# A change to a kernel

A Trainium2 kernel in raw Bass. Each change is traced through the code before it is run; then its result is given, and at the end why.

## The inputs

From the reference program:

~~~python
D_MODEL = 1024
BATCH = 1
SEQ = 256
DEPTH = 2
D_CONV_A = 512
CONV_A_WIDTH = 3
D_CONV_B = 512
CONV_B_WIDTH = 31
N_HEADS = 16
HEAD_DIM = 64
D_ATTN = N_HEADS * HEAD_DIM
BLOCK_Q = 128
N_GROUPS = 4
EXPERTS_PER_GROUP = 8
N_EXPERTS = N_GROUPS * EXPERTS_PER_GROUP
TOP_K = 2
D_EXPERT = 512
ROW_CHUNK = 256
LN_EPS = 1e-5
DEEPNORM_ALPHA = (2 * DEPTH) ** 0.25
DEEPNORM_BETA = (8 * DEPTH) ** -0.25
N_EVEN = (DEPTH + 1) // 2
N_ODD = DEPTH // 2
D_IN_EVEN = 3 * D_CONV_A + 2 * D_CONV_B
D_MIX_EVEN = D_CONV_A + D_CONV_B
RMS_EPS = 1e-6
ROPE_THETA = 500000.0
SSD_HEAD_DIM = 64
SSD_D_INNER = D_MODEL
SSD_HEADS = SSD_D_INNER // SSD_HEAD_DIM
SSD_GROUPS = 4
SSD_D_STATE = 128
SSD_CONV = 4
SSD_CHUNK = 256
SSD_CONV_DIM = SSD_D_INNER + 2 * SSD_GROUPS * SSD_D_STATE
DIL_PAIRS = ((128, 1), (512, 4), (2048, 16))
DIL_HEAD_DIM = 64
DIL_HEADS_PER_GROUP = 8
DIL_HEADS = DIL_HEADS_PER_GROUP * len(DIL_PAIRS)
DIL_QKV = DIL_HEADS * DIL_HEAD_DIM
MOBA_HEAD_DIM = 64
def setup_inputs(seed=0):
    out = dict(first_inputs(seed))
    for name, value in second_inputs(seed + 1).items():
        if name != "x":
            out[name + "_2"] = value
    return out
def setup_inputs(seed=0):
    import zlib
    import numpy as np
    out = dict(_drawn_inputs(seed))
    spreads = {}
    factors = {'even_conv_b_bias': 3.97,
     'even_norm_b_b': 7.411,
     'router_group_b': 8.0,
     'router_expert_b': 6.291,
     'even_conv_b_2': 6.188,
     'even_q_norm_2': 8.0,
     'even_k_norm_2': 8.0,
     'odd_norm_w_2': 5.751,
     'odd_q_norm_2': 8.0,
     'odd_k_norm_2': 8.0}
    for name, (base, spread) in spreads.items():
        noise = np.random.default_rng([zlib.crc32(name.encode()), seed]).standard_normal(out[name].shape)
        drawn = base * np.exp(spread * noise) if base else spread * noise
        out[name] = jnp.asarray(drawn.astype(out[name].dtype))
    for name, factor in factors.items():
        out[name] = (out[name] * factor).astype(out[name].dtype)
    return out
~~~

## The kernel

This version passes the check below. Parts that the changes do not touch are left out, as marked.

~~~python
from contextlib import ExitStack
import numpy as np
import concourse.bass as bass
from concourse import mybir
F32 = mybir.dt.float32
I32 = mybir.dt.int32
ALU = mybir.AluOpType
ACT = mybir.ActivationFunctionType
AX = mybir.AxisListType.X
P = 128
TOK = 256
D = 1024
KT = D // P
ALPHA = 4 ** 0.25
LN_EPS, RMS_EPS = 1e-5, 1e-6
NEG = -1e30
EXPERTS, GROUPS, PER_GROUP = 32, 4, 8
QUAD = 4
# ... lines 19 to 24 stand in the diff
SB_PAIRS = SB_HEADS // 2
SSD_HEADS = 16
CONV_A, CONV_B = 3, 31
DIAG_TAPS = 7
VECTOR_TAPS = CONV_B - DIAG_TAPS
# ... lines 30 to 36 left out
STAGE_CHUNKS = [7, QUAD_CHUNKS * QUADS, 8, QUAD_CHUNKS * QUADS, 19, 10]
BASE = [sum(STAGE_CHUNKS[:n]) for n in range(len(STAGE_CHUNKS))]
CONV, MOE0, STICK, MOE1, SSD, MOBA = range(6)
TURNS = ["x0", "x1", "x2", "x3", "h4", "qk0", "y4", "qk1", "qk2", "h5", "qk3", "qk4"]
TURN = {name: n for n, name in enumerate(TURNS)}
def layout(items):
    at, out = 0, {}
# ... lines 44 to 57 left out
def constants():
# ... lines 59 to 61 left out
    def put(name, value, at=0):
        a, b = CONST[name]
        value = np.asarray(value, np.float32)
        c[:, a + at:a + at + value.shape[-1]] = value
    put("ident", row == col)
    put("alpha", (row == col) * np.float32(ALPHA))
    put("upto", row <= col)
    put("ones", np.ones((P, P)))
# ... lines 70 to 76 stand in the diff
        out = []
        for t, s in ((0, 0), (1, 0), (1, 1)):
# ... lines 79 to 96 left out
def build(nc, a, out, first=0, last=5):
# ... lines 98 to 100 left out
    turn = {n: k for k, n in enumerate(turns)}
    base, at = {}, 0
    for n in on:
        base[n] = at
# ... lines 105 to 109 left out
    with ctx:
# ... lines 111 to 113 left out
        def sem(name):
            if name not in sems:
                sems[name] = ctx.enter_context(nc.semaphore(name))
            return sems[name]
# ... lines 118 to 125 left out
        ps = ctx.enter_context(nc.psum_tensor("ps", [P, 8, 512], F32))
        def bank(b):
            return ps[:, b, :]
        def C(name):
            return con[:, CONST[name][0]:CONST[name][1]]
# ... lines 131 to 140 left out
        ident, ones = C("ident"), C("ones")
        x = x_w[:, :].rearrange("p (t c) -> p t c", t=2)
        xT = xT_w.rearrange("p (k t) -> p k t", k=KT)
        lnr = ln_w.rearrange("p (r c) -> p r c", r=2)
# ... lines 145 to 151 left out
        mv = sm(4, "p (t s) -> p t s", t=2)
        rstd = sm(2, "p (t s) -> p t s", t=2)
        lg = sm(72, "p (t n) -> p t n", t=2)
        gm = sm(2, "p (t n) -> p t n", t=2)
        ge = sm(8, "p (t n) -> p t n", t=2)
        gate = sm(2, "p (t n) -> p t n", t=2)
        g1h = sm(8, "p (t n) -> p t n", t=2)
        tie4 = sm(8, "p (t n) -> p t n", t=2)
        picked = sm(64, "p (t g j) -> p t g j", t=2, g=4)
        el = sm(16, "p (t n) -> p t n", t=2)
        tie8 = sm(16, "p (t n) -> p t n", t=2)
        top = sm(4, "p (n t o) -> p n t o", n=2, t=2)
# ... lines 164 to 168 left out
        s32 = sm(64, "p (t n) -> p t n", t=2)
        wt32 = sm(64, "p (t n) -> p t n", t=2)
        rankm = sm(72, "p (t n) -> p t n", t=2)
        cnt_f = sm(1)
        ge_m = sm(8, "p (t n) -> p t n", t=2)
        gap, gidx = sm(2), sm(2)
        cnt_i = sb("cnt_i", 1, I32)
        root_w = sb("root_w", 3 * TOK)
        x_in = sem("x_in")
        const_in = sem("const_in")
        ln_in = sem("ln_in")
        w_in = [sem(f"w_in{s}") for s in range(RING)]
        chunk_done = sem("chunk_done")
        transposed = sem("transposed")
        moved_T = sem("moved_T")
        x_ready = [sem(f"x_ready{t}") for t in range(2)]
        tile_out = sem("tile_out")
# ... lines 186 to 189 left out
        def wait_x(eng, stage, tiles=(0, 1)):
            for t in tiles:
                if stage == first:
                    eng.wait_ge(x_in, 32)
                else:
                    eng.wait_ge(x_ready[t], stage - first)
        def out_no(stage):
            return sum(n not in (MOE0, MOE1) for n in on if n <= stage)
# ... lines 198 to 200 left out
            def add(self, ins):
                ins.then_inc(self.sem, 1)
                self.n += 1
# ... lines 204 to 208 left out
            def run(self, ins):
                self.add(ins)
                self.settle()
# ... lines 212 to 222 left out
        r = Region()
        pick = r(2 * P, "p (t e s) -> p t e s", t=2, e=QUAD)
# ... lines 225 to 230 stand in the diff
        extra = [w.rearrange("p (k n) -> p k n", k=4) for w in extra_words]
        pick_w = root_w[:, 0:2 * P].rearrange("p (t e s) -> p t e s", t=2, e=QUAD)
        back = root_w[:, 2 * P:2 * P + TOK]
# ... lines 234 to 254 left out
        def sq_words(n):
            at = 0 if n == 0 and SSD in on else 4096
            return arena[:, at:at + D]
        def rope_words(n):
            at = D + (0 if n == 0 and SSD in on else 4096)
# ... lines 260 to 271 left out
        at_h = at_qk
# ... lines 273 to 281 left out
        def layer_no(stage):
            return sum(s in on for s in (MOE0, MOE1) if s <= stage)
# ... lines 284 to 295 left out
        def _(sp):
            sp.dma_start(con[:, 0:P], a["constants"][:, 0:P]).then_inc(x_in, 16)
            sp.dma_start(x, a["x"][0].rearrange("(t p) c -> p t c", p=P)).then_inc(x_in, 16)
            def load(g, src):
                if seq[g] >= RING:
                    sp.wait_ge(chunk_done, in_ring[seq[g] - RING] + 1)
                sp.dma_start(slots[slot(g)], src).then_inc(w_in[slot(g)], 16)
# ... lines 303 to 306 left out
            def experts(stage, layer):
                b0 = base[stage]
                for j in range(QUAD_CHUNKS):
                    if j not in EXTRA:
# ... lines 311 to 318 stand in the diff
                        .then_inc(sem("m_spare_in" if j == SPARE else "m_extra_in"), 16)
                for j in range(QUAD_CHUNKS):
                    load(b0 + QUAD_CHUNKS + j, expert_chunk(layer, 1, j))
                with sp.Fori(2, QUADS) as i:
                    for j in range(QUAD_CHUNKS):
                        b = slot(b0 + QUAD_CHUNKS + j)
                        sp.wait_ge(chunk_done, i * QUAD_CHUNKS + (b0 + j - RING + 1))
                        sp.dma_start(slots[b], expert_chunk(layer, i, j))\
                            .then_inc(w_in[b], 16)
                sp.wait_ge(sem("m_counted"), layer + 1)
                n = sp.value_load(cnt_i[0:1, :], min_val=0, max_val=TOK)
                more_chunk = sem(f"m{layer}_more_chunk")
                with sp.If(n > SLOTS):
                    sp.wait_ge(chunk_done, b0 + QUAD_CHUNKS * QUADS)
                    with sp.Fori(0, ROUNDS - 1) as rnd:
                        with sp.If(n - rnd * SLOTS > SLOTS):
                            with sp.Fori(0, QUADS) as i:
                                for j in range(QUAD_CHUNKS):
                                    if j % RING == 0:
                                        sp.wait_ge(more_chunk, rnd * (QUAD_CHUNKS * QUADS)
# ... lines 339 to 360 left out
        def _(pool):
            step = Steps(pool, "pool_step")
            def rotate(grp, gains):
                mul = ALU.mult
                for w in range(2):
# ... lines 366 to 384 left out
                    x1, x2 = qk[:, :, :, 0:8], qk[:, :, :, 8:16]
                    cos, sin = (C(n).rearrange("p (t j) -> p t j", t=2).unsqueeze(2)
                                .broadcast_to([P, 2, 8, 8]) for n in ("cos", "sin"))
                    part = rope_words(grp)
# ... lines 389 to 396 left out
            for n, stage in enumerate(on):
                if stage <= MOE1:
                    kind = "ffn" if stage % 2 else "mix"
                    if n:
                        for t in range(2):
                            pool.wait_ge(x_ready[t], n)
                    if kind == "ffn":
                        pool.wait_ge(chunk_done, base[stage] + SPARE + 1)
                    for k, v in enumerate((a[f"ln_{kind}_g"], a[f"ln_{kind}_b"])):
                        pool.dma_start(lnr[:, k, :], v[stage // 2:stage // 2 + 1, :]
                                       .broadcast_to([P, D])).then_inc(ln_in, 16)
                if stage == STICK:
                    for pr in range(SB_PAIRS):
                        sp = sk_sp[:, pr % 2]
                        pool.wait_ge(sem("sk_sp"), pr + 1)
# ... lines 412 to 423 stand in the diff
                    pool.wait_ge(sem("ss_y_taken"), 1)
                    for t in range(2):
                        pool.tensor_tensor(ss_y[:, t], ss_y[:, t], ss_z[:, t], ALU.mult)\
# ... lines 427 to 429 left out
                    pool.tensor_tensor(y4, y4, ss_ss.unsqueeze(2).broadcast_to([P, 8, 256]),
                                       ALU.mult).then_inc(sem("ss_y"), 1)
                    rotate(1, gains)
                    rotate(2, gains)
                if stage == MOBA:
                    rotate(g_no(3), gains)
# ... lines 436 to 453 stand in the diff
                for m in range(4):
                    o = ps[:, b0 + m // 2, (m % 2) * TOK:(m % 2 + 1) * TOK]
                    for k in range(KT):
                        ins = pe.matmul(o, w[:, k, m * P:(m + 1) * P], xT[:, k, :],
                                        start=(k == 0), stop=(k == KT - 1))
                ins.then_inc(chunk_done, 1)
            def tokens(g, b0):
# ... lines 461 to 466 left out
                ins.then_inc(chunk_done, 1)
# ... lines 468 to 472 left out
            def output_tile(g0, n_chunks, mixT, scale, c, t, seeded=False):
# ... lines 474 to 485 left out
                if t == 1:
                    ins.then_inc(chunk_done, 1)
                elif c == n_chunks - 1:
                    ins.then_inc(tile_out, 1)
            def output(g0, n_chunks, mixT, scale, first_chunk=0, before=lambda c, t: None):
                for c in range(first_chunk, n_chunks):
                    for t in range(2):
                        before(c, t)
# ... lines 494 to 500 stand in the diff
                pe.wait_ge(const_in, 32)
# ... lines 502 to 509 left out
                for m in range(4):
                    o = ps[:, 6 + m // 2, (m % 2) * TOK:(m % 2 + 1) * TOK]
                    for k in range(DIAG_TAPS):
                        at = VECTOR_TAPS + k
# ... lines 514 to 532 left out
            def moe_round(tag, rnd, chunk, arrived, peeled, place):
                def s(name):
                    return sem(f"{tag}_{name}")
                def gather(half):
                    for k in range(4):
                        for t in range(2):
                            kk = 4 * half + k
                            ins = pe.matmul(ps[:, 6 + half, k * P:(k + 1) * P],
                                            x[:, t, kk * P:(kk + 1) * P],
                                            pick[:, t].rearrange("p e s -> p (e s)"),
                                            start=(t == 0), stop=(t == 1))
# ... lines 544 to 557 stand in the diff
                                for q in range(QUAD):
                                    ins = pe.matmul(
                                        ps[q * SLOTS:(q + 1) * SLOTS, 4 + e % 2, 0:TOK]
# ... lines 561 to 566 left out
                            ins.then_inc(chunk, 1)
                    def turn_hidden(e):
# ... lines 569 to 575 stand in the diff
                            turn_hidden(e - 1)
                    pe.wait_ge(s("weighted"), i + (n2 + 1))
                    pe.wait_ge(s("hidden_turned"), i * QUAD + (n2 * QUAD + QUAD - 1))
                    for t in range(2):
                        ins = pe.transpose(ps[:, 4, t * P:(t + 1) * P],
# ... lines 581 to 590 stand in the diff
                        w = chunk_at(2 * QUAD + k)
                        for n in range(2):
                            for e in range(QUAD):
# ... lines 594 to 598 left out
                        ins.then_inc(chunk, 1)
                    pe.wait_ge(s("yg_moved"), i * 2 + (n2 * 2 + 2))
                    pe.wait_ge(s("back_moved"), i + (n2 + 1))
                    for t in range(2):
                        for n in range(2):
# ... lines 604 to 631 stand in the diff
                        g = b0 + QUAD_CHUNKS + j
                        eng.wait_ge(w_in[slot(g)], i * (16 * QUAD_CHUNKS // RING)
                                    + 16 * (seq[g] // RING + 1 - QUAD_CHUNKS // RING))
                    elif j in EXTRA:
                        if j == EXTRA[0]:
                            eng.wait_ge(sem("m_extra_in"), 16 * (len(EXTRA) - 1) * (layer + 1))
                        elif j == SPARE:
                            eng.wait_ge(sem("m_spare_in"), 16 * (layer + 1))
                    else:
                        arrive(eng, b0 + j)
# ... lines 642 to 644 left out
                pe.wait_ge(sem("m_counted"), layer + 1)
                n = pe.value_load(cnt_i[0:1, :], min_val=0, max_val=TOK)
                with pe.If(n > SLOTS):
                    pe.sem_inc(sem(f"m{layer}_more_chunk"), 1)
                    with pe.Fori(0, ROUNDS - 1) as rnd:
                        with pe.If(n - rnd * SLOTS > SLOTS):
                            def more(eng, i, j):
                                if j % RING == 0:
                                    eng.wait_ge(sem(f"m{layer}_more_in"),
                                                rnd * (16 * QUAD_CHUNKS * QUADS)
                                                + i * (16 * QUAD_CHUNKS) + 16 * (j + RING))
                            moe_round(f"m{layer}_more", rnd, sem(f"m{layer}_more_chunk"), more,
                                      None, lambda j: slot4[j % RING])
# ... lines 658 to 664 stand in the diff
                pe.wait_ge(sem("sk_taken"), 1)
                tokens(g + 2, 4)
                units = [(c, part) for c in (3, 4, 5) for part in range(2)]
                def fill():
                    c, part = units.pop(0)
# ... lines 670 to 779 left out
            def attention(grp, ahead, extra=None):
# ... lines 781 to 838 left out
                mix(3)
# ... lines 840 to 846 stand in the diff
                    for k in range(KT):
                        ins = pe.matmul(ps[:, 0, t * 16:(t + 1) * 16], xT[:, k, t * P:(t + 1) * P],
                                        dw[:, k, :], start=(k == 0), stop=(k == KT - 1))
# ... lines 850 to 918 left out
                def before(c, t):
# ... lines 920 to 928 left out
                    elif (c, t) == (2, 0):
                        pe.wait_ge(sem("at_mixT"), 1)
                output(g + 16, 3, mixT12, None, before=before)
# ... lines 932 to 938 stand in the diff
                        half(kind, g + n, part, 4 + 2 * (n % 2))
                no = 1 if SSD in on else 0
                attention(g_no(3), [(kind, g + 4 + n) for n, kind in enumerate("qkv")])
                def first_weights():
                    pe.wait_ge(sem("at_weighed"), no + 1)
# ... lines 944 to 946 left out
                pe.wait_ge(sem("at_weighed"), no + 2)
                pe.wait_ge(sem("at_pT_moved"), 8 * (g_no(4) + 1))
                weights_T(1, 4)
                pe.wait_ge(sem("at_mixT"), no + 1)
                def before(c, t):
                    if (c, t) == (1, 0):
                        pe.wait_ge(sem("at_mixT"), no + 2)
# ... lines 954 to 961 left out
        def _(act):
            step = Steps(act, "act_step")
            roots = [0]
            def roots_table():
# ... lines 966 to 973 stand in the diff
                                   bank(b).rearrange("p (k c) -> p k c", k=4), ACT.Copy,
# ... lines 975 to 985 stand in the diff
            def conv_mixers():
                g = base[CONV]
                move_T("x0", xT)
                act.wait_ge(const_in, 32)
                taps = Q("conv_b")
                for m in range(4):
                    for k in range(DIAG_TAPS):
                        at = m * CONV_B + VECTOR_TAPS + k
                        act.activation(cv_diag[:, m, k, :], ident, ACT.Copy,
                                       scale=taps[:, at:at + 1]).then_inc(sem("cv_diag"), 1)
# ... lines 996 to 999 left out
                act.activation(cv_a.rearrange("p (b m) t -> p b (m t)", b=2), two_banks(4),
                               ACT.Copy).then_inc(sem("cv_a_out"), 1)
# ... lines 1002 to 1005 left out
                for m in range(4):
                    act.activation(cv_mixT[:, 4 + m, :], cv_g[:, m, :], ACT.Silu,
# ... lines 1008 to 1015 stand in the diff
                n1, n2 = rnd * (QUADS + 1), rnd * QUADS
# ... lines 1017 to 1024 stand in the diff
                        act.activation(hidT[:, e, :], ps[:, 4 + e % 2, 0:P],
                                       ACT.Copy).then_inc(s("hidden_turned"), 1)
                    for e in range(QUAD):
                        act.wait_ge(chunk, i * QUAD_CHUNKS + (first_chunk + 2 * e + 2))
                        act.activation(sg[:, e % 2, :], ps[:, 4 + e % 2, 0:P],
                                       ACT.Silu).then_inc(s("silu"), 1)
                        if e:
# ... lines 1032 to 1043 stand in the diff
                act.activation(dexp[:, :, 0], gap, ACT.Exp).then_inc(sem("exp_out"), 1)
                silu_table()
                moe_round("m", layer, chunk_done, base[stage])
                act.wait_ge(sem("m_counted"), layer + 1)
                n = act.value_load(cnt_i[0:1, :], min_val=0, max_val=TOK)
                with act.If(n > SLOTS):
                    with act.Fori(0, ROUNDS - 1) as rnd:
                        with act.If(n - rnd * SLOTS > SLOTS):
# ... lines 1052 to 1058 stand in the diff
                def take(c):
                    done(g + c)
                    kind, half = c % 3, c // 3
# ... lines 1062 to 1081 left out
                for n in range(SB_PAIRS + 2):
                    if n < SB_PAIRS:
                        act.wait_ge(sem("sk_az"), n + 1)
                        step.run(act.activation(sk_l[:, n % 2], sk_l[:, n % 2], ACT.Exp,
                                                scale=-1.0))
# ... lines 1087 to 1096 left out
                        take(3 + n // 2)
                    if n >= 2:
# ... lines 1099 to 1106 stand in the diff
                    if grp or kind == "k":
                        act.wait_ge(sem("head_v"), 2 * grp + (kind == "k"))
                    act.activation(sq_words(grp).rearrange("p (t c) -> p t c", t=2), two_banks(b),
# ... lines 1110 to 1254 left out
        def _(dve):
            step = Steps(dve, "dve_step")
            mul, add, sub, eq = ALU.mult, ALU.add, ALU.subtract, ALU.is_equal
            roots = [0]
            def two_banks(b):
                return ps[:, b:b + 2, :]
            def move_T(name, dst, banks=None, column=None):
                if banks is None:
                    banks = (1, 3) if name[0] == "q" else (2, 3)
                for b in banks:
                    kk = b % 2
                    dve.wait_ge(transposed, 4 * turn[name] + b + 1)
                    o = dst[:, 4 * kk:4 * kk + 4, (b // 2) * P:(b // 2 + 1) * P]
                    i = bank(b).rearrange("p (k c) -> p k c", k=4)
                    if column is None:
                        ins = dve.tensor_copy(o, i)
                    else:
# ... lines 1272 to 1323 stand in the diff
                        if k:
                            step.settle_but(3)
# ... lines 1326 to 1377 left out
            def first_max(values, n, rev, vmax, one):
                tie = (tie4 if n == 4 else tie8)
                rv = rev.unsqueeze(1).broadcast_to([P, 2, n])
                step.run(dve.tensor_reduce(vmax, values, AX, ALU.max))
                step.run(dve.tensor_tensor(tie, values, vmax.unsqueeze(2).broadcast_to([P, 2, n]),
                                           eq))
# ... lines 1384 to 1404 stand in the diff
                    dve.tensor_tensor(pick_w, pick, wt, mul).then_inc(s("weighted"), 1)
                    dve.wait_ge(s("weighted"), i + (n2 + 1))
                    choose(bass.ds(i * QUAD + QUAD, QUAD))
                    for e in range(QUAD):
                        dve.wait_ge(s("silu"), i * QUAD + (n2 * QUAD + e + 1))
                        if e >= 2:
                            dve.wait_ge(s("turning"), i * QUAD + (n2 * QUAD + e - 1))
# ... lines 1412 to 1431 stand in the diff
                step.run(dve.tensor_reduce(el, picked.rearrange("p t g j -> p t j g"), AX, add))
# ... lines 1433 to 1440 stand in the diff
                    return dve.tensor_tensor(o.rearrange("p t (g j) -> p t g j", g=4),
# ... lines 1442 to 1450 stand in the diff
                step.run(dve.reciprocal(w12[:, 0, :, 0], w12[:, 1, :, 0]))
                step.run(dve.tensor_tensor(w12[:, 1, :, 0], w12[:, 0, :, 0], dexp[:, :, 0], mul))
                step.run(dve.tensor_tensor(w8, one_hot[:, 0], w12[:, 0].broadcast_to([P, 2, 8]),
                                           mul))
                step.run(dve.tensor_tensor(tie8, one_hot[:, 1], w12[:, 1].broadcast_to([P, 2, 8]),
# ... lines 1456 to 1474 stand in the diff
                        with dve.If(n - rnd * SLOTS > SLOTS):
# ... lines 1476 to 1485 stand in the diff
                move_T("x2", xT)
# ... lines 1487 to 1765 left out
    def put(name, value):
        p[:, PARAM[name][0]:PARAM[name][1]] = value.reshape(P, -1)
# ... lines 1768 to 1807 left out
~~~

## The check

Each version is built for the chip and then run in the instruction-level simulator with its race detector on. The run must end, and the outputs must be finite and agree with the reference within bounds. A version can fail by a data race, a semaphore race, a deadlock, NaN or inf, wrong values, a read of memory that it has not written, or a refusal by the build. The simulator fills memory that was never written with NaN and refuses most reads of bytes that still belong to an earlier tile.

## Change 1, to the kernel above

~~~diff
--- before.py
+++ after.py
@@ -19,6 +19,7 @@
 QUADS = EXPERTS // QUAD
 SLOTS = P // QUAD
 ROUNDS = TOK // SLOTS
+SEAT = 16384.0
 FFN = 512
 QUAD_CHUNKS = 3 * QUAD
 SB_HEADS = 16
@@ -70,7 +71,7 @@
     put("before", row < col)
     put("from_on", row >= col)
     put("mean", np.full((P, P), 1.0 / 512))
-    put("iota", np.broadcast_to(np.arange(SLOTS), (P, SLOTS)))
+    put("iota", np.broadcast_to(SEAT + np.arange(SLOTS), (P, SLOTS)))
     put("rev8", np.broadcast_to(8 - np.arange(8), (P, 8)))
     put("rev4", np.broadcast_to(4 - np.arange(4), (P, 4)))
     def blocks(valid, keys_first):
@@ -225,6 +226,7 @@
         xg = r(KT * P, "p (k s) -> p k s", k=KT)
         sg = r(2 * P, "p (b c) -> p b c", b=2)
         hid = r(2 * P, "p (b c) -> p b c", b=2)
+        lgT = hid.rearrange("p b c -> p (b c)")
         hidT = r(QUAD * P, "p (e c) -> p e c", e=QUAD)
         yg = r(D)
         extra_words = [r(SLOT_WORDS) if j != SPARE else spare_w[:, :] for j in EXTRA]
@@ -311,8 +313,7 @@
                         load(b0 + j, expert_chunk(layer, 0, j))
                         continue
                     if j == EXTRA[0] and stage != first:
-                        for t in range(2):
-                            sp.wait_ge(x_ready[t], stage - first)
+                        sp.wait_ge(chunk_done, b0)
                     if j == SPARE:
                         sp.wait_ge(sem("logits"), layer_no(stage))
                     sp.dma_start(extra_words[j - EXTRA[0]], expert_chunk(layer, 0, j))\
@@ -412,12 +413,6 @@
                         pool.tensor_tensor(sp, sp, C("stick_mul").unsqueeze(1)
                                            .broadcast_to([P, 2, HEAD_COLS]), ALU.mult)\
                             .then_inc(sem("sk_spm"), 1)
-                if stage in (MOE0, MOE1):
-                    pool.wait_ge(ln_in, 32 * (n + 1))
-                    pool.wait_ge(sem("normed"), layer_no(stage))
-                    step.run(pool.tensor_tensor(x[:, 0], x[:, 0], lnr[:, 0, :], ALU.mult))
-                    pool.tensor_tensor(x[:, 0], x[:, 0], lnr[:, 1, :], ALU.add)\
-                        .then_inc(x_ready[0], 1)
                 gains = Q("qk4") if stage == SSD else Q("qk5")
                 if stage == SSD:
                     rotate(0, gains)
@@ -436,18 +431,24 @@
                     rotate(g_no(4), gains)
         @block.tensor
         def _(pe):
-            def transposes(name, src, ready=lambda t: None):
-                for b in range(4):
+            def transposes(name, src, ready=lambda t, kk: None, tiles=(0, 1)):
+                for b in range(2 * tiles[0], 2 * tiles[-1] + 2):
                     t, kk = b // 2, b % 2
-                    if kk == 0:
-                        ready(t)
+                    ready(t, kk)
                     for j in range(4):
                         k = 4 * kk + j
                         ins = pe.transpose(bank(b)[:, j * P:(j + 1) * P],
                                            src[:, t, k * P:(k + 1) * P], ident)
                     ins.then_inc(transposed, 1)
-            def wait_T(name):
-                pe.wait_ge(moved_T, 4 * (turn[name] + 1))
+            def wait_T(name, n=4):
+                pe.wait_ge(moved_T, 4 * turn[name] + n)
+            def normed(stage):
+                def ready(t, kk):
+                    if kk == 0 and stage != first:
+                        pe.wait_ge(sem("x_half"), 2 * (stage - first - 1) + t + 1)
+                    elif stage != first or kk == 0:
+                        wait_x(pe, stage, (t,))
+                return ready
             def channels(g, b0):
                 arrive(pe, g)
                 w = slot8[slot(g)]
@@ -494,7 +495,7 @@
                         output_tile(g0, n_chunks, mixT, scale, c, t)
             def conv_mixers():
                 g = base[CONV]
-                transposes("x0", x, lambda t: wait_x(pe, CONV, (t,)))
+                transposes("x0", x, lambda t, kk: wait_x(pe, CONV, (t,)))
                 wait_T("x0")
                 channels(g, 4)
                 channels(g + 1, 6)
@@ -544,14 +545,16 @@
                     ins.then_inc(s("gathered"), 1)
                 n1, n2 = rnd * (QUADS + 1), rnd * QUADS
                 pe.wait_ge(s("picked"), n1 + 1)
+                gather(0)
                 gather(1)
-                gather(0)
                 def quad(i, chunk_at):
                     def up(e):
                         if e >= 2:
                             pe.wait_ge(s("hidden_turned"), i * QUAD + (n2 * QUAD + e - 1))
                         for half in range(2):
                             j = 2 * e + half
+                            if e == 0:
+                                pe.wait_ge(s("xg_high" if half else "xg_low"), i + (n1 + 1))
                             arrived(pe, i, j)
                             w = chunk_at(j)
                             for k in range(4):
@@ -569,7 +572,6 @@
                         pe.wait_ge(s("hidden"), i * QUAD + (n2 * QUAD + e + 1))
                         pe.transpose(ps[:, 4 + e % 2, 0:P], hid[:, e % 2, :],
                                      ident).then_inc(s("turning"), 1)
-                    pe.wait_ge(s("xg_moved"), i * 2 + (n1 * 2 + 2))
                     for e in range(QUAD):
                         up(e)
                         if e:
@@ -581,10 +583,11 @@
                                            pick_w[:, t].rearrange("p e s -> p (e s)"), ident)
                     ins.then_inc(s("turned"), 1)
                     pe.wait_ge(s("picked"), i + (n1 + 2))
+                    gather(0)
                     gather(1)
-                    gather(0)
                     turn_hidden(QUAD - 1)
-                    pe.wait_ge(s("xg_moved"), i * 2 + (n1 * 2 + 4))
+                    pe.wait_ge(s("xg_low"), i + (n1 + 2))
+                    pe.wait_ge(s("xg_high"), i + (n1 + 2))
                     pe.wait_ge(s("hidden_turned"), i * QUAD + (n2 * QUAD + QUAD))
                     for k in range(4):
                         arrived(pe, i, 2 * QUAD + k)
@@ -604,28 +607,41 @@
                             ins = pe.matmul(bank(2 * t + n), back[:, t * P:(t + 1) * P],
                                             yg[:, n * 512:(n + 1) * 512], start=False,
                                             stop=False, skip_group_check=True)
-                    ins.then_inc(s("scattered"), 1)
+                        ins.then_inc(s("scattered"), 1)
                 if peeled:
                     quad(0, peeled)
                 with pe.Fori(1 if peeled else 0, QUADS) as i:
                     quad(i, place)
             def experts(stage, layer):
-                transposes(f"x{stage}", x, lambda t: wait_x(pe, stage, (t,)))
-                wait_T(f"x{stage}")
+                no, name = layer_no(stage), f"x{stage}"
                 rw = Q("router_w").rearrange("p (l k n) -> p l k n", l=2, k=KT)
-                for t in range(2):
+                def router(t):
                     for k in range(KT):
-                        ins = pe.matmul(ps[:, 4, t * 36:(t + 1) * 36], xT[:, k, t * P:(t + 1) * P],
-                                        rw[:, layer, k, :], start=(k == 0), stop=(k == KT - 1))
-                ins.then_inc(sem("logits"), 1)
+                        ins = pe.matmul(ps[0:36, 6, t * P:(t + 1) * P], rw[:, layer, k, :],
+                                        xT[:, k, t * P:(t + 1) * P],
+                                        start=(k == 0), stop=(k == KT - 1))
+                    ins.then_inc(sem("routed"), 1)
+                def logits(t):
+                    pe.wait_ge(sem("lgT_moved"), 2 * (no - 1) + t + 1)
+                    return pe.transpose(ps[:, 4, t * 36:(t + 1) * 36],
+                                        lgT[0:36, t * P:(t + 1) * P], ident[0:36, 0:36])
+                transposes(name, x, normed(stage), (0,))
+                wait_T(name, 2)
+                router(0)
+                transposes(name, x, normed(stage), (1,))
+                logits(0)
+                wait_T(name)
+                router(1)
+                logits(1).then_inc(sem("logits"), 1)
                 residual(C("alpha"))
-                pe.wait_ge(sem("chosen"), layer_no(stage))
+                pe.wait_ge(sem("chosen"), no)
                 pe.matmul(ps[:, 5, 0:32], C("before"), s32[:, 0, :], start=True, stop=True)
                 pe.matmul(ps[:, 5, 32:64], ones, s32[:, 0, :], start=True, stop=False)
-                pe.matmul(ps[:, 5, 32:64], C("before"), s32[:, 1, :], start=False, stop=True)
+                pe.matmul(ps[:, 5, 32:64], C("before"), s32[:, 1, :], start=False, stop=True)\
+                    .then_inc(sem("ranked"), 1)
                 pe.matmul(ps[:, 5, 64:96], ones, s32[:, 0, :], start=True, stop=False)
                 pe.matmul(ps[:, 5, 64:96], ones, s32[:, 1, :], start=False, stop=True)\
-                    .then_inc(sem("ranked"), 1)
+                    .then_inc(sem("totalled"), 1)
                 b0 = base[stage]
                 def arrived(eng, i, j):
                     if not isinstance(i, int):
@@ -658,7 +674,7 @@
                     pe.sem_inc(sem(f"m{layer}_more_over"), 1)
             def stick_breaking():
                 g = base[STICK]
-                transposes("x2", x, lambda t: wait_x(pe, STICK, (t,)))
+                transposes("x2", x, normed(STICK))
                 wait_T("x2")
                 channels(g, 4)
                 channels(g + 1, 6)
@@ -840,7 +856,7 @@
                 fill()
             def ssd_dilated():
                 g = base[SSD]
-                transposes("h4", at_h, lambda t: pe.wait_ge(sem(f"h_ready{t}"), 1))
+                transposes("h4", at_h, lambda t, kk: pe.wait_ge(sem(f"h_ready{t}"), 1))
                 wait_T("h4")
                 dw = Q("dt_w").rearrange("p (k n) -> p k n", k=KT)
                 for t in range(2):
@@ -932,7 +948,8 @@
             def block_attention():
                 g = base[MOBA]
                 transposes("h5", at_h,
-                           lambda t: pe.wait_ge(sem(f"h_ready{t}"), 2 if first <= SSD else 1))
+                           lambda t, kk: pe.wait_ge(sem(f"h_ready{t}"),
+                                                    2 if first <= SSD else 1))
                 wait_T("h5")
                 for n, kind in enumerate(("q", "k", "v", "gate")):
                     for part in range(2):
@@ -966,8 +983,8 @@
                 act.preload_act_table_set("natural_log_exp_and_others")
             def silu_table():
                 act.preload_act_table_set("silu_and_others")
-            def move_T(name, dst, scale=1.0):
-                for b in (0, 2) if name[0] == "q" else (0, 1):
+            def move_T(name, dst, scale=1.0, banks=None):
+                for b in banks or ((0, 2) if name[0] == "q" else (0, 1)):
                     act.wait_ge(transposed, 4 * turn[name] + b + 1)
                     kk = b % 2
                     act.activation(dst[:, 4 * kk:4 * kk + 4, (b // 2) * P:(b // 2 + 1) * P],
@@ -975,11 +992,11 @@
                                    scale=scale).then_inc(moved_T, 1)
             def done(g):
                 act.wait_ge(chunk_done, g + 1)
-            def root(n):
+            def root(n, at=0):
                 roots[0] += 1
                 act.wait_ge(sem("squares"), roots[0])
-                y = root_w[:, TOK:TOK + n]
-                step.run(act.activation(y, root_w[:, 0:n], ACT.Ln))
+                y = root_w[:, TOK + at:TOK + at + n]
+                step.run(act.activation(y, root_w[:, at:at + n], ACT.Ln))
                 act.activation(y, y, ACT.Exp, scale=-0.5).then_inc(sem("roots"), 1)
             def two_banks(b):
                 return ps[:, b:b + 2, :]
@@ -1008,8 +1025,8 @@
                                    bias=Q("norm_b")[:, m:m + 1], scale=Q("norm_g")[:, m:m + 1])\
                         .then_inc(sem("cv_mixed"), 1)
                 roots_table()
-                root(1)
-                root(1)
+                root(1, 0)
+                root(1, 1)
             def moe_round(tag, rnd, chunk, first_chunk):
                 def s(name):
                     return sem(f"{tag}_{name}")
@@ -1017,8 +1034,8 @@
                 def move_xg(count):
                     act.wait_ge(s("gathered"), count)
                     act.activation(xg[:, 4:8, :], ps[:, 7, :].rearrange("p (k s) -> p k s", k=4),
-                                   ACT.Copy).then_inc(s("xg_moved"), 1)
-                move_xg(n1 * 2 + 1)
+                                   ACT.Copy).then_inc(s("xg_high"), 1)
+                move_xg(n1 * 2 + 2)
                 with act.Fori(0, QUADS) as i:
                     def move_hidden(e):
                         act.wait_ge(s("turning"), i * QUAD + (n2 * QUAD + e + 1))
@@ -1032,12 +1049,19 @@
                             move_hidden(e - 1)
                     act.wait_ge(s("turned"), i + (n2 + 1))
                     act.activation(back, ps[:, 4, 0:TOK], ACT.Copy).then_inc(s("back_moved"), 1)
-                    move_xg(i * 2 + (n1 * 2 + 3))
+                    move_xg(i * 2 + (n1 * 2 + 4))
                     move_hidden(QUAD - 1)
                     act.wait_ge(chunk, i * QUAD_CHUNKS + (first_chunk + QUAD_CHUNKS))
                     act.activation(yg[:, 0:512], bank(6), ACT.Copy).then_inc(s("yg_moved"), 1)
             def experts(stage, layer):
-                move_T(f"x{stage}", xT)
+                def move_lgT(t):
+                    act.wait_ge(sem("routed"), 2 * (layer_no(stage) - 1) + t + 1)
+                    act.activation(lgT[0:36, t * P:(t + 1) * P], ps[0:36, 6, t * P:(t + 1) * P],
+                                   ACT.Copy).then_inc(sem("lgT_moved"), 1)
+                move_T(f"x{stage}", xT, banks=(0, 1))
+                move_lgT(0)
+                move_T(f"x{stage}", xT, banks=(2,))
+                move_lgT(1)
                 act.wait_ge(sem("exp_arg"), 2 * layer_no(stage) - 1)
                 act.activation(ge, ge_m, ACT.Exp).then_inc(sem("exp_out"), 1)
                 act.wait_ge(sem("exp_arg"), 2 * layer_no(stage))
@@ -1052,7 +1076,8 @@
                             moe_round(f"m{layer}_more", rnd, sem(f"m{layer}_more_chunk"),
                                       rnd * (QUAD_CHUNKS * QUADS) + 1)
                 roots_table()
-                root(2)
+                root(1, 0)
+                root(1, 1)
             def stick_breaking():
                 g = base[STICK]
                 move_T("x2", xT)
@@ -1099,8 +1124,8 @@
                         act.wait_ge(sem("sk_o"), n - 1)
                         act.activation(sk_mixT[:, n - 2, :], ps[:, 4 + n % 2, 0:TOK], ACT.Copy)\
                             .then_inc(sem("sk_oT"), 1)
-                root(1)
-                root(1)
+                root(1, 0)
+                root(1, 1)
             def take(grp, kind, g, b=0):
                 act.wait_ge(chunk_done, g + 1)
                 if kind in "qk":
@@ -1272,52 +1297,68 @@
                         f = column[:, 4 * kk:4 * kk + 4].unsqueeze(2).broadcast_to([P, 4, P])
                         ins = dve.tensor_tensor(o, i, f, mul)
                     ins.then_inc(moved_T, 1)
-            def inv_root(o, i, scale, eps):
+            def root_parts(o, at=0):
                 n = int(np.prod(o.shape[1:]))
                 dims = {2: "p (a) -> p a", 3: "p (a b) -> p a b"}[len(o.shape)]
                 size = {} if len(o.shape) == 2 else {"b": o.shape[2]}
-                v, y, w = (root_w[:, TOK * q:TOK * q + n].rearrange(dims, **size)
-                           for q in range(3))
+                return (root_w[:, TOK * q + at:TOK * q + at + n].rearrange(dims, **size)
+                        for q in range(3))
+            def root_begin(o, i, scale, eps, at=0):
+                v, y, w = root_parts(o, at)
                 dve.tensor_scalar(v, i, scale, eps, mul, add).then_inc(sem("squares"), 1)
                 roots[0] += 1
-                dve.wait_ge(sem("roots"), roots[0])
+                return roots[0]
+            def root_end(o, n, at=0):
+                v, y, w = root_parts(o, at)
+                dve.wait_ge(sem("roots"), n)
                 step.run(dve.tensor_tensor(w, v, y, mul))
                 step.run(dve.tensor_tensor(w, w, y, mul))
                 step.run(dve.tensor_scalar(w, w, -0.5, 1.5, mul, add))
                 step.run(dve.tensor_tensor(o, y, w, mul))
+            def inv_root(o, i, scale, eps):
+                root_end(o, root_begin(o, i, scale, eps))
             def layer_norm(stage):
-                split = stage in (CONV, STICK)
+                rows = 32 * (stage - first + 1)
+                begun = {}
+                def arrived(t):
+                    if stage in (MOE0, MOE1):
+                        dve.wait_ge(sem("m_scattered"), 2 * QUADS * layer_no(stage) - 1 + t)
+                    elif t == 0:
+                        dve.wait_ge(tile_out, out_no(stage))
+                    else:
+                        dve.wait_ge(chunk_done, base[stage] + STAGE_CHUNKS[stage])
                 def statistics(t):
                     for n in range(2):
                         step.add(dve.bn_stats(stats[:, t, n, :], bank(2 * t + n)))
                     step.settle()
                     step.run(dve.bn_aggr(mv[:, t, :], stats[:, t].rearrange("p n s -> p (n s)")))
+                    begun[t] = root_begin(rstd[:, t], mv[:, t, 1:2], 1.0, LN_EPS, t)
+                def centred(t):
+                    dve.wait_ge(ln_in, rows)
+                    step.add(dve.scalar_tensor_tensor(
+                        x[:, t].rearrange("p (n c) -> p n c", n=2), two_banks(2 * t),
+                        mv[:, t, 0:1], lnr[:, 0, :].rearrange("p (n c) -> p n c", n=2),
+                        sub, mul))
                 def scaled(t):
-                    return dve.tensor_scalar(x[:, t].rearrange("p (n c) -> p n c", n=2),
-                                             two_banks(2 * t), mv[:, t, 0:1], rstd[:, t, 0:1],
-                                             sub, mul)
-                def gained(t):
-                    dve.wait_ge(ln_in, 32 * (stage - first + 1))
-                    step.run(dve.tensor_tensor(x[:, t], x[:, t], lnr[:, 0, :], mul))
-                    dve.tensor_tensor(x[:, t], x[:, t], lnr[:, 1, :], add)\
-                        .then_inc(x_ready[t], 1)
-                if split:
-                    for t in range(2):
-                        if t == 0:
-                            dve.wait_ge(tile_out, out_no(stage))
-                        else:
-                            dve.wait_ge(chunk_done, base[stage] + STAGE_CHUNKS[stage])
-                        statistics(t)
-                        inv_root(rstd[:, t], mv[:, t, 1:2], 1.0, LN_EPS)
-                        step.run(scaled(t))
-                        gained(t)
+                    root_end(rstd[:, t], begun[t], t)
+                    for n in range(2):
+                        part = x[:, t, n * 512:(n + 1) * 512]
+                        ins = dve.scalar_tensor_tensor(part, part, rstd[:, t, 0:1],
+                                                       lnr[:, 1, n * 512:(n + 1) * 512], mul, add)
+                        ins.then_inc(x_ready[t] if n else sem("x_half"), 1)
+                arrived(0)
+                statistics(0)
+                centred(0)
+                if stage in (MOE0, MOE1):
+                    arrived(1)
+                    statistics(1)
+                    scaled(0)
                 else:
-                    statistics(0)
+                    scaled(0)
+                    arrived(1)
                     statistics(1)
-                    inv_root(rstd[:, :, 0], mv[:, :, 1], 1.0, LN_EPS)
-                    scaled(0).then_inc(sem("normed"), 1)
-                    step.run(scaled(1))
-                    gained(1)
+                centred(1)
+                scaled(1)
             def taps(src, dst, w, n, which, bias=None):
                 for k in which:
                     for m in range(4):
@@ -1384,21 +1425,24 @@
                 step.run(dve.tensor_tensor(tie, tie, rv, mul))
                 step.run(dve.tensor_reduce(gidx, tie, AX, ALU.max))
                 step.run(dve.tensor_tensor(one, rv, gidx.unsqueeze(2).broadcast_to([P, 2, n]), eq))
-            def moe_round(tag, rnd, chunk, first_chunk):
+            dims = [P, 2, QUAD, SLOTS]
+            places = C("iota").unsqueeze(1).unsqueeze(1).broadcast_to(dims)
+            def pick_four(four):
+                rk = rankm[:, :, four].unsqueeze(3).broadcast_to(dims)
+                return dve.tensor_tensor(pick, places, rk, eq)
+            def moe_round(tag, rnd, chunk, first_chunk, choose_first=True):
                 def s(name):
                     return sem(f"{tag}_{name}")
                 n1, n2 = rnd * (QUADS + 1), rnd * QUADS
-                dims = [P, 2, QUAD, SLOTS]
-                places = C("iota").unsqueeze(1).unsqueeze(1).broadcast_to(dims)
                 def choose(four):
-                    rk = rankm[:, :, four].unsqueeze(3).broadcast_to(dims)
-                    dve.tensor_tensor(pick, places, rk, eq).then_inc(s("picked"), 1)
+                    pick_four(four).then_inc(s("picked"), 1)
                 def move_xg(count):
                     dve.wait_ge(s("gathered"), count)
                     dve.tensor_copy(xg[:, 0:4, :], ps[:, 6, :].rearrange("p (k s) -> p k s", k=4))\
-                        .then_inc(s("xg_moved"), 1)
-                choose(slice(0, QUAD))
-                move_xg(n1 * 2 + 2)
+                        .then_inc(s("xg_low"), 1)
+                if choose_first:
+                    choose(slice(0, QUAD))
+                move_xg(n1 * 2 + 1)
                 with dve.Fori(0, QUADS) as i:
                     dve.wait_ge(s("gathered"), i * 2 + (n1 * 2 + 2))
                     wt = wt32[:, :, bass.ds(i * QUAD, QUAD)].unsqueeze(3).broadcast_to(dims)
@@ -1412,20 +1456,27 @@
                         dve.tensor_tensor(hid[:, e % 2, :], sg[:, e % 2, :],
                                           ps[:, 4 + e % 2, P:TOK], mul)\
                             .then_inc(s("hidden"), 1)
-                    move_xg(i * 2 + (n1 * 2 + 4))
+                    move_xg(i * 2 + (n1 * 2 + 3))
                     dve.wait_ge(chunk, i * QUAD_CHUNKS + (first_chunk + QUAD_CHUNKS))
                     dve.tensor_copy(yg[:, 512:], bank(7)).then_inc(s("yg_moved"), 1)
             def experts(stage, layer):
                 no = layer_no(stage)
-                move_T(f"x{stage}", xT)
+                dve.memset(rankm[:, :, 32:], 0.0).then_inc(sem("padded"), 1)
+                move_T(f"x{stage}", xT, banks=(3,))
+                dve.wait_ge(sem("padded"), no)
                 dve.wait_ge(sem("logits"), no)
                 rb = Q("router_b")[:, 36 * layer:36 * layer + 36]
                 step.run(dve.tensor_tensor(lg, ps[:, 4, 0:72].rearrange("p (t n) -> p t n", t=2),
                                            rb.unsqueeze(1).broadcast_to([P, 2, 36]), add))
-                gmax = gm[:, :, 0]
-                first_max(lg[:, :, 0:4], 4, C("rev4"), gmax, g1h)
+                gmax, rv4 = gm[:, :, 0], C("rev4").unsqueeze(1).broadcast_to([P, 2, 4])
+                step.run(dve.tensor_reduce(gmax, lg[:, :, 0:4], AX, ALU.max))
                 dve.tensor_tensor(ge_m, lg[:, :, 0:4], gm.broadcast_to([P, 2, 4]), sub)\
                     .then_inc(sem("exp_arg"), 1)
+                dve.wait_ge(sem("exp_arg"), 2 * no - 1)
+                step.run(dve.scalar_tensor_tensor(tie4, ge_m, 0.0, rv4, eq, mul))
+                step.run(dve.tensor_reduce(gidx, tie4, AX, ALU.max))
+                step.run(dve.tensor_tensor(g1h, rv4, gidx.unsqueeze(2).broadcast_to([P, 2, 4]),
+                                           eq))
                 step.run(dve.tensor_tensor(
                     picked, lg[:, :, 4:36].rearrange("p t (g j) -> p t g j", g=4),
                     g1h.unsqueeze(3).broadcast_to([P, 2, 4, 8]), mul))
@@ -1433,8 +1484,6 @@
                 first_max(el, 8, C("rev8"), top[:, 0, :, 0], one_hot[:, 0])
                 step.run(dve.scalar_tensor_tensor(el, one_hot[:, 0], -3e38, el, mul, add))
                 first_max(el, 8, C("rev8"), top[:, 1, :, 0], one_hot[:, 1])
-                dve.tensor_tensor(gap, top[:, 1, :, 0], top[:, 0, :, 0], sub)\
-                    .then_inc(sem("exp_arg"), 1)
                 step.run(dve.tensor_tensor(s8, one_hot[:, 0], one_hot[:, 1], add))
                 four = [P, 2, 4, 8]
                 def spread(o, i):
@@ -1442,9 +1491,17 @@
                                              g1h.unsqueeze(3).broadcast_to(four),
                                              i.unsqueeze(2).broadcast_to(four), mul)
                 spread(s32, s8).then_inc(sem("chosen"), 1)
+                dve.tensor_tensor(gap, top[:, 1, :, 0], top[:, 0, :, 0], sub)\
+                    .then_inc(sem("exp_arg"), 1)
                 dve.wait_ge(sem("exp_out"), 2 * no - 1)
                 gt = gate[:, :, 0]
                 step.run(dve.tensor_reduce(gt, ge, AX, add))
+                dve.wait_ge(sem("chosen"), no)
+                dve.wait_ge(sem("ranked"), no)
+                step.run(dve.scalar_tensor_tensor(
+                    rankm[:, :, 0:32], s32, SEAT,
+                    ps[:, 5, 0:64].rearrange("p (t n) -> p t n", t=2), mul, add))
+                pick_four(slice(0, QUAD)).then_inc(sem("m_picked"), 1)
                 dve.wait_ge(sem("exp_out"), 2 * no)
                 step.run(dve.tensor_scalar(w12[:, 1, :, 0], dexp[:, :, 0], 1.0, None, add))
                 step.run(dve.tensor_tensor(w12[:, 1, :, 0], w12[:, 1, :, 0], gt, mul))
@@ -1456,19 +1513,14 @@
                                            mul))
                 step.run(dve.tensor_tensor(w8, w8, tie8, add))
                 step.run(spread(wt32, w8))
-                step.run(dve.memset(rankm, -1.0))
-                dve.wait_ge(sem("ranked"), no)
-                step.run(dve.scalar_tensor_tensor(
-                    rankm[:, :, 0:32], ps[:, 5, 0:64].rearrange("p (t n) -> p t n", t=2), 1.0,
-                    s32, add, mul))
-                step.run(dve.tensor_scalar(rankm[:, :, 0:32], rankm[:, :, 0:32], -1.0, None, add))
+                dve.wait_ge(sem("totalled"), no)
                 step.run(dve.tensor_reduce(cnt_f, ps[:, 5, 64:96], AX, ALU.max))
                 dve.tensor_copy(cnt_i[:, :], cnt_f).then_inc(sem("m_counted"), 1)
-                moe_round("m", layer, chunk_done, base[stage])
+                moe_round("m", layer, chunk_done, base[stage], False)
                 dve.wait_ge(sem("m_counted"), layer + 1)
                 n = dve.value_load(cnt_i[0:1, :], min_val=0, max_val=TOK)
                 with dve.If(n > SLOTS):
-                    dve.wait_ge(sem("m_scattered"), QUADS * (layer + 1))
+                    dve.wait_ge(sem("m_scattered"), 2 * QUADS * (layer + 1))
                     dve.tensor_scalar(rankm, rankm, -float(SLOTS), None, add)\
                         .then_inc(sem(f"m{layer}_more_lowered"), 1)
                     with dve.Fori(0, ROUNDS - 1) as rnd:
@@ -1476,10 +1528,10 @@
                             dve.wait_ge(sem(f"m{layer}_more_lowered"), rnd + 1)
                             moe_round(f"m{layer}_more", rnd, sem(f"m{layer}_more_chunk"),
                                       rnd * (QUAD_CHUNKS * QUADS) + 1)
-                            dve.wait_ge(sem(f"m{layer}_more_scattered"), rnd * QUADS + QUADS)
+                            dve.wait_ge(sem(f"m{layer}_more_scattered"),
+                                        rnd * (2 * QUADS) + 2 * QUADS)
                             dve.tensor_scalar(rankm, rankm, -float(SLOTS), None, add)\
                                 .then_inc(sem(f"m{layer}_more_lowered"), 1)
-                dve.wait_ge(sem("m_scattered"), QUADS * (layer + 1))
                 layer_norm(stage)
             def stick_breaking():
                 g = base[STICK]
~~~

### Trace

1. The hunks in order.
- `SEAT = 16384.0`; `iota` becomes SEAT + 0..31.
- `lgT`, a [P, 256] alias of `hid`.
- SP: the `EXTRA[0]` load waits `chunk_done >= b0` in place of both `x_ready`.
- Pool: the gain and bias of tile 0 removed for MoE stages.
- PE: `transposes` takes `tiles` and `ready(t, kk)`; `normed` waits `x_half`; `gather(0)` runs first; `xg_moved` splits into `xg_low`, `xg_high`; `scattered` counts per tile.
- PE `experts`: router into `ps[0:36, 6]`, transposed into bank 4; `routed`, `lgT_moved`, `totalled` are new.
- ACT: `banks` in `move_T`, `root(n, at)`, `move_lgT`.
- DVE: `root_begin`/`root_end`, new `layer_norm`, `pick_four`, `padded`, new `rankm`, doubled `m_scattered` waits.

2. `x_half`, first = 0. Each `layer_norm` increments it for t = 0, then t = 1. Stage 1 waits 1 and 2, stage 2 waits 3 and 4, stage 3 waits 5 and 6. For kk = 1, `wait_x` covers columns 512 onward. The counts match, one engine increments.

3. `moved_T` in `experts`, turn 1. ACT moves banks 0, 1, 2; DVE moves bank 3 after `transposed >= 8`. `wait_T(name, 2)` waits 6. Can the DVE increment fill it? Tile 1's transposes are issued after that wait, so only banks 0 and 1 count. `wait_T(name)` waits 8, all four.

4. Banks 6 and 4. `router(0)` writes `ps[0:36, 6, 0:128]`; ACT reads it after `routed`. `router(1)` writes the same bank, but after `logits(0)` waited on `lgT_moved >= 1`. `gather(0)` writes bank 6 after `picked`, which follows `logits`, which follows `lgT_moved >= 2`. `logits(t)` has a [36, 128] input, a [36, 36] identity and a [128, 36] fp32 output. With row tiles both start at partition 0. These close.

5. `lgT` in the arena. ACT writes it after `routed`, behind `x_half`, behind `arrived(0)`. In stage 1 that is `tile_out`, raised at c = last, t = 0 of the conv output. The t = 1 matmuls still read `cv_mixT` at that point in the conv stage. PE issued them before the MoE transposes, and the Trainium skill, "TensorE: Matmul & The Clock Gate", states matmuls complete in program order, so `routed` follows them. The overlap of regions is left out. The later DVE write of `hid` follows `logits`.

6. SP's extra loads. `chunk_done >= b0` is the last output chunk of the prior stage, t = 1, so the mix operands have been read. The layer norm touches `x`, `lnr`, `root_w` and small words. Whether `stats` lies in the arena is left out.

7. `xg` counts, rnd = 0. `gathered`: 1 (bank 6), 2 (bank 7), then 3, 4 for i = 0. DVE reads bank 6 at 1 and 2i+3, ACT bank 7 at 2 and 2i+4. `up(0)` waits i+1 on each half; the down step waits i+2 on both before writing banks 6, 7. At i = 7 the counts are 9 each, equal to n1 of the next round. DVE rewrites `xg[:, 0:4]` after `gathered`, which follows the up matmuls on PE.

8. `pick` against the gathers. `choose` sits after `gathered >= 2i+2`. The early `pick_four` follows the previous layer's end; it raises `m_picked` once and `choose_first=False` removes the other, so 9 per round holds.

9. Values of `rankm`. Chosen: 16384 + rank, exact in fp32. Unchosen: a count of at most 255, lowered later, never equal to SEAT + slot. Columns 32:36 are 0. The memset follows all earlier DVE reads by semaphored steps and `padded` orders the later read.

10. Bank 5. `ranked` now fires after the third matmul. PE goes on at once:
`pe.matmul(ps[:, 5, 64:96], ones, s32[:, 0, :], start=True, stop=False)` and its partner, which raises `totalled`. DVE runs `dve.wait_ge(sem("ranked"), no)` and then reads `ps[:, 5, 0:64]`. Is that read ordered against the two matmuls into columns 64:96? DVE waits on `totalled` only much later, before `tensor_reduce(cnt_f, ...)`. PE has no wait between the third and fourth matmul. The waits DVE passes between raising `chosen` and the read, its own step wait apart, are `exp_out >= 2no-1`, `chosen` and `ranked`; `exp_out` comes from ACT after `exp_arg`, unrelated to PE's bank-5 writes. Both accesses span all 128 partitions of bank 5. The Trainium skill, "PSUM — Partial Sum Buffer", states that a TensorE write and a VectorE read on one bank and quadrant collide even at disjoint columns, and that guarding goes by bank. Before the change `ranked` stood on the fifth matmul, which closed this. Now nothing orders the DVE read with matmuls four and five: a bank conflict, first in MOE0.

11. Layer norm banks. `scattered` now fires after t = 0 (banks 0, 1) and t = 1 (banks 2, 3). Layer 1 waits 15 and 16, layer 2 waits 31 and 32. DVE reads banks 0, 1 while PE writes 2, 3, disjoint. With extra rounds, `more_scattered` reaches 16(rnd+1) first. In `centred(0)`, `x[:, 0]` is written after count 15, which follows the last gathers.

12. Same-engine order in `layer_norm`. `centred` uses `step.add`; the `step.run` calls of `root_end` or `statistics(1)` settle before `part` is read. The body of `settle` is left out. `root_begin` for t = 1 writes `root_w[:, 1]` while ACT handles column 0 and writes column 256; distinct words. Those words alias `pick_w` (0:256), last read by the `turned` transposes, and `back` (512:768), where `w` writes column 512 + t. In `scaled(0)` the write to 512 follows `arrived(1)`, count 16, so both scatters are done. `roots` counts: two per norm on each side.

13. `lnr`. Pool reloads after both `x_ready`, raised by the last reads of each tile. The formula (x − mean)·g·rstd + b equals the old one. Each `scalar_tensor_tensor` takes at most one PSUM tensor input.

14. Weighing. Steps 2 to 9 and 11 to 13 close on printed lines, apart from arena overlaps that are left out. Step 10 does not close: the missing order exists on every schedule, in the first MoE stage, with no earlier fault found. The bytes are disjoint and the values would be right, so the run could pass if the detector went by address only; the check counts a bank conflict as a data race. The forecast is a data race on PSUM bank 5 between the DVE read of `ps[:, 5, 0:64]` and the PE writes of `ps[:, 5, 64:96]`.

Verdict before the run: it fails with a data race (chance of passing: 20 in 100).

### Result

The version failed with a data race.

~~~text
PsumBankConflict: PSUM bank conflict (core 0): DVE READ(ps) and the earlier PE WRITE(ps) both use PSUM bank 5, partitions 0-31, and nothing orders them: the earlier instruction is PE instruction #291 and engine DVE is only synchronized with PE instructions through #289.
Prior Instruction I-1330 :  PE Matmult out=[dt.float32@ps_set+2624:[[4096, 128], [1, 32]]] in=[dt.float32@small_set+332:[[640, 128], [1, 32]], dt.float32@constants_sb_set+384:[[3660, 128], [1, 128]]] start_tensor_calc=False stop_tensor_calc=True tile_size=(128, 128) tile_position=(0, 0)  update:S[totalled]++1
Current Instruction I-6131 : DVE TensorScalarPtr wait:S[ranked]>=1 out=[dt.float32@small_set+428:[[640, 128], [36, 2], [1, 32]]] in=[dt.float32@small_set+300:[[640, 128], [1, 64]], 16384, dt.float32@ps_set+2560:[[4096, 128], [1, 64]]] op0=AluOpType.mult reverse0=False op1=AluOpType.add reverse1=False apply_transpose=False is_tensor_scalar_addr=False is_scalar_tensor_tensor=True is_tensor_tensor_scan=False negate_second_output=False  update:S[dve_step]++1
~~~

## Trying a fix

Step 10 found this fault. In the message, `ranked` synchronizes DVE through PE #289, the third matmul; PE #291 raises `totalled` at `ps_set+2624`, which is bank 5, column 64. DVE reads `ps_set+2560`, columns 0:64. The totals need a free bank, so `ranked` can stay early.

~~~diff
--- before.py
+++ after.py
@@ -640,6 +640,6 @@
                 pe.matmul(ps[:, 5, 32:64], C("before"), s32[:, 1, :], start=False, stop=True)\
                     .then_inc(sem("ranked"), 1)
-                pe.matmul(ps[:, 5, 64:96], ones, s32[:, 0, :], start=True, stop=False)
-                pe.matmul(ps[:, 5, 64:96], ones, s32[:, 1, :], start=False, stop=True)\
+                pe.matmul(ps[:, 4, 64:96], ones, s32[:, 0, :], start=True, stop=False)
+                pe.matmul(ps[:, 4, 64:96], ones, s32[:, 1, :], start=False, stop=True)\
                     .then_inc(sem("totalled"), 1)
                 b0 = base[stage]
@@ -1515,5 +1515,5 @@
                 step.run(spread(wt32, w8))
                 dve.wait_ge(sem("totalled"), no)
-                step.run(dve.tensor_reduce(cnt_f, ps[:, 5, 64:96], AX, ALU.max))
+                step.run(dve.tensor_reduce(cnt_f, ps[:, 4, 64:96], AX, ALU.max))
                 dve.tensor_copy(cnt_i[:, :], cnt_f).then_inc(sem("m_counted"), 1)
                 moe_round("m", layer, chunk_done, base[stage], False)
~~~

The totals move to bank 4, whose logits DVE has read before `chosen`, for which PE waits. Bank 5 then has no PE write until after `picked`, which follows the rank read. `up(0)` next writes bank 4 only after `xg_low`, raised by DVE after the `cnt_f` reduction. No count changes. The remaining risk is a second fault behind the first, in the new layer norm or in arena overlaps that are left out. Chance of passing: 84 in 100.

The patched version passed the check.

The run raised no bank conflict and no other fault in the patched version; it was not run on a chip. The patch cures the fault: the total matmuls now write `ps[:, 4, 64:96]`, and `ranked` stays on the third matmul, so the early rank read is kept and no overlap is given up. Waiting for `totalled` before the rank read would also order the pair, but would take back that early start.

## Why change 1 failed

The deciding rule comes from the Trainium skill, "PSUM — Partial Sum Buffer": two engines may not use one bank and quadrant at once, even at disjoint columns. The same page says a chip raises `PSUM_COLLISION` and the reader can get wrong data, so a chip is harmed whenever the accesses overlap in time (not run). Before the change, `ranked` on the last of the five matmuls covered all their writes to the bank.

The trace in hindsight. Step 10 decided it. Step 12 is false on one point: `back = root_w[:, 2 * P:2 * P + TOK]` is columns 256:512, not 512:768, so `w` at column 512 + t does not alias it. The words that do are those of `y`, which ACT writes at columns 256 and 257. Of the scatter matmuls only those for t = 0 read them, and those are done at count 15, before `squares` is raised. The slip did not bear on the result. Step 14's doubt about an address-only detector is settled: the conflict is reported by bank and partitions. Steps 5, 6 and 12 rested on left-out lines (arena overlaps, the place of `stats`, the body of `settle`); the patched version keeps those lines unchanged and the simulator raised nothing on them.

To carry over. When a semaphore increment moves to an earlier matmul so that a reader can start sooner, list the matmuls that now follow it and check that, until PE waits for the reader, none writes a PSUM bank and quadrant that the reader touches; disjoint columns of one bank and quadrant do not make it safe.
